# A change to a kernel

A Trainium2 kernel in Tile. Each change is traced through the code before it is run; then its result is given, and at the end why.

## The inputs

From the reference program:

~~~python
D_MODEL = 1024
BATCH = 1
SEQ = 512
DEPTH = 1
HEAD_DIM = 64
N_FOX_HEADS = 8
N_NSA_HEADS = 8
N_NSA_KV = 2
NSA_GROUP = N_NSA_HEADS // N_NSA_KV
FOX_WIDTH = N_FOX_HEADS * HEAD_DIM
NSA_WIDTH = N_NSA_HEADS * HEAD_DIM
MIX_WIDTH = FOX_WIDTH + NSA_WIDTH
KV_WIDTH = N_NSA_KV * HEAD_DIM
CMP_LEN = 32
CMP_STRIDE = 16
CMP_HIDDEN = 256
SEL_LEN = 64
SEL_TOPK = 16
WINDOW = 512
Q_BLOCK = 128
SEL_Q_BLOCK = 64
D_FF = 4 * D_MODEL
ROPE_THETA = 10000.0
EPS = 1e-6
NEG = -1e30
FORCE_BONUS = 1e4
IN_SIZES = [FOX_WIDTH, FOX_WIDTH, FOX_WIDTH, N_FOX_HEADS,
            NSA_WIDTH,
            KV_WIDTH, KV_WIDTH,
            KV_WIDTH, KV_WIDTH,
            KV_WIDTH, KV_WIDTH,
            3 * N_NSA_HEADS]
N_IN = sum(IN_SIZES)
kernel_name = "hymba_fox_nsa_hybrid_layer"
_drawn_inputs = setup_inputs
def setup_inputs(seed: int = 0) -> dict:
    key = jax.random.key(seed)
    ks = jax.random.split(key, 24)
    nrm = lambda k, shape, fan: jax.random.normal(k, shape, jnp.float32) * (fan ** -0.5)
    gain = lambda k, shape: 1.0 + 0.02 * jax.random.normal(k, shape, jnp.float32)
    small = lambda k, shape: 0.01 * jax.random.normal(k, shape, jnp.float32)
    L = DEPTH
    return {
        "x": jax.random.normal(ks[0], (BATCH, SEQ, D_MODEL), jnp.float32),
        "g_attn": gain(ks[1], (L, D_MODEL)),
        "w_in": nrm(ks[2], (L, D_MODEL, N_IN), D_MODEL),
        "b_f": jax.random.uniform(ks[3], (L, N_FOX_HEADS), jnp.float32, 1.0, 5.0),
        "b_gate": small(ks[4], (L, 3 * N_NSA_HEADS)),
        "cmpk_pe": 0.1 * jax.random.normal(ks[5], (L, CMP_LEN, HEAD_DIM), jnp.float32),
        "cmpk_w1": nrm(ks[6], (L, CMP_LEN * HEAD_DIM, CMP_HIDDEN), CMP_LEN * HEAD_DIM),
        "cmpk_b1": small(ks[7], (L, CMP_HIDDEN)),
        "cmpk_w2": nrm(ks[8], (L, CMP_HIDDEN, HEAD_DIM), CMP_HIDDEN),
        "cmpk_b2": small(ks[9], (L, HEAD_DIM)),
        "cmpv_pe": 0.1 * jax.random.normal(ks[10], (L, CMP_LEN, HEAD_DIM), jnp.float32),
        "cmpv_w1": nrm(ks[11], (L, CMP_LEN * HEAD_DIM, CMP_HIDDEN), CMP_LEN * HEAD_DIM),
        "cmpv_b1": small(ks[12], (L, CMP_HIDDEN)),
        "cmpv_w2": nrm(ks[13], (L, CMP_HIDDEN, HEAD_DIM), CMP_HIDDEN),
        "cmpv_b2": small(ks[14], (L, HEAD_DIM)),
        "g_fox": gain(ks[15], (L, FOX_WIDTH)),
        "g_nsa": gain(ks[16], (L, NSA_WIDTH)),
        "w_out": nrm(ks[17], (L, MIX_WIDTH, D_MODEL), MIX_WIDTH),
        "g_mlp": gain(ks[18], (L, D_MODEL)),
        "w_up": nrm(ks[19], (L, D_MODEL, D_FF), D_MODEL),
        "w_down": nrm(ks[20], (L, D_FF, D_MODEL), D_FF),
        "g_final": gain(ks[21], (D_MODEL,)),
    }
def setup_inputs(seed=0):
    import zlib
    import numpy as np
    out = dict(_drawn_inputs(seed))
    spreads = {}
    factors = {'b_gate': 22.968,
     'cmpk_pe': 4.236,
     'cmpk_b1': 29.959,
     'cmpk_b2': 22.641,
     'cmpv_b1': 7.964,
     'cmpv_b2': 4.281,
     'g_fox': 70.728,
     'g_nsa': 72.661,
     'g_mlp': 14.045,
     'g_final': 21.904}
    for name, (base, spread) in spreads.items():
        noise = np.random.default_rng([zlib.crc32(name.encode()), seed]).standard_normal(out[name].shape)
        drawn = base * np.exp(spread * noise) if base else spread * noise
        out[name] = __import__('jax').numpy.asarray(drawn.astype(out[name].dtype))
    for name, factor in factors.items():
        out[name] = (out[name] * factor).astype(out[name].dtype)
    return out
~~~

## The kernel

This version passes the check below. Parts that the changes do not touch are left out, as marked.

~~~python
import math
from collections import deque
from contextlib import ExitStack
import numpy as np
import concourse.bass as bass
import concourse.tile as tile
from concourse import mybir
F32 = mybir.dt.float32
F32R = mybir.dt.float32r
AF = mybir.ActivationFunctionType
ALU = mybir.AluOpType
P = 128
D = 1024
S = 512
NT = 4
NK = 8
DH = 64
NSTK = 20
NWARM = 10
ON_POOL = {5, 8, 11, 14, 17} | set(range(22, 34))
BIG = 1e30
EPS = 1e-6
GELU_C = math.sqrt(2.0 / math.pi)
C_GA, C_GM, C_GF, C_GN, C_BFG, C_PEK, C_PEV, C_SEL = 0, 8, 16, 20, 24, 25, 41, 57
C_ID = 72
C_MASK = C_ID + 128
C_MC = C_MASK + 512
C_CQ = C_MC + 128
C_CK = C_CQ + 512
C_CC = C_CK + 512
C_B1 = C_CC + 128
C_B2 = C_B1 + 512
C_W2 = C_B2 + 128
C_END = C_W2 + 256
def hybrid_layer(tc, x, xT, wp, wfg, cst, gfin, out):
    nc = tc.nc
    uid = [0]
    def nm(s):
        uid[0] += 1
        return f"{s}_{uid[0]}"
    def f32(ap):
        return ap.bitcast(F32)
    stacks = {}
    def open_pool(name, side, **kw):
        stacks[name] = ExitStack()
        return stacks[name].enter_context(tc.tile_pool(name=name, bufs=1, side=side, reuse_waits="tile", **kw))
    def close_pool(*names):
        for n in names:
            stacks.pop(n).close()
    order = tc.manual_schedule(engines={mybir.EngineType.PE})
    order.__enter__()
    nc.scalar.preload_act_table_set("natural_log_exp_and_others")
# ... lines 53 to 59 left out
    psp = psum.enter_context(tc.tile_pool(name="psp", bufs=1, space=bass.MemoryType.PSUM))
    n_banks = {"S": 2, "T": 2, "O": 2, "acc": 2}
    def stk(n, dt=F32R):
        return pp.tile([P, S], dt, tag="stk", name=nm(n), bufs=NSTK)
    def big(n, dt=F32R):
        return xp.tile([P, 8, S], dt, tag="big", name=nm(n), bufs=2)
    def t6(n, shape, dt=F32):
        return atp.tile(shape, dt, tag="t6", name=nm(n), bufs=4)
    def t8(n, dt=F32R):
        return atp.tile([P, 4, S], dt, tag="t8", name=nm(n), bufs=2)
    def w2k(n, dt=F32):
        return atp.tile([P, S], dt, tag="w2", name=nm(n), bufs=4)
    def bank(tag):
        return psp.tile([P, 512], F32, tag=tag, name=nm(tag), bufs=n_banks[tag])
    def sub(eng, o, a, b):
        eng.tensor_tensor(o, a, b, op=ALU.subtract)
    next_piece = [0]
    class Ring:
        def __init__(self, pool, nh, nr):
            self.pool, self.nh, self.nr, self.queue = pool, nh, nr, deque()
        def load(self, parts=1, before=None):
            i = next_piece[0]
            next_piece[0] += 1
            raw = self.pool.tile([P, 1024], F32, tag="wr", name=nm("wr"), bufs=self.nr)
            hi = self.pool.tile([P, 1024], F32R, tag="wh", name=nm("wh"), bufs=self.nh)
            lo = self.pool.tile([P, 1024], F32R, tag="wl", name=nm("wl"), bufs=self.nh)
            for k in range(parts):
                if before is not None:
                    before(k)
                c = slice(k * 1024 // parts, (k + 1) * 1024 // parts)
                nc.sync.dma_start(raw[:, c], wp[i, :, c])
                nc.scalar.activation(hi[:, c], raw[:, c], AF.Copy)
                sub(nc.gpsimd if i in ON_POOL else nc.vector, lo[:, c], raw[:, c], f32(hi[:, c]))
            return hi, lo
        def piece(self):
            if not self.queue:
                self.ahead()
            return self.queue.popleft()
        def ahead(self, n=1):
            for _ in range(n):
                self.queue.append(self.load())
    ring = Ring(rp, 3, 2)
    def mm3(ps, lh, ll, rh, rl, first, last):
        nc.tensor.matmul(ps, lh, rh, start=first, stop=False)
        nc.tensor.matmul(ps, ll, rh, start=False, stop=False)
        nc.tensor.matmul(ps, lh, rl, start=False, stop=last)
    def rsqrt(ss, scale, n, rname):
        v = cp.tile([P, n], F32, tag=f"rv{n}", name=nm("rv"), bufs=2)
        r = cp.tile([P, n], F32, tag=rname, name=nm(rname))
        t = cp.tile([P, n], F32, tag=f"rt{n}", name=nm("rt"), bufs=2)
        nc.vector.tensor_scalar(v, ss, scale, EPS, op0=ALU.mult, op1=ALU.add)
        nc.scalar.activation(t, v, AF.Ln)
        nc.scalar.activation(r, t, AF.Exp, scale=-0.5)
        nc.vector.tensor_mul(t, r, r)
        nc.vector.tensor_mul(t, t, v)
        nc.vector.tensor_scalar(t, t, -0.5, 1.5, op0=ALU.mult, op1=ALU.add)
        nc.vector.tensor_mul(r, r, t)
        return r
    warm = w2k("warm")[:, 0:P]
    nc.gpsimd.memset(warm, 0.0)
    ps = bank("acc")
    for _ in range(NWARM):
        nc.tensor.matmul(ps[:, 0:P], warm, warm, start=True, stop=True)
    c1 = cp.tile([P, C_ID], F32, name="c1")
# ... lines 124 to 127 left out
    pek, pev = c1[:, C_PEK:C_PEK + 16], c1[:, C_PEV:C_PEV + 16]
    xh, xl = big("xh"), big("xl")
    def load_x(k0, n):
        raw = t6("xr", [P, 2, S])
        nc.sync.dma_start(raw[:, 0:n, :], xT[:, k0:k0 + n, :])
        for k in range(n):
            kt = k0 + k
            nc.scalar.activation(xh[:, kt, :], raw[:, k, :], AF.Copy, scale=ga[:, kt:kt + 1])
            nc.vector.scalar_tensor_tensor(xl[:, kt, :], raw[:, k, :], ga[:, kt:kt + 1], f32(xh[:, kt, :]),
                                           op0=ALU.mult, op1=ALU.subtract)
    def natural_group(tags, first=False, between=None):
        banks = [bank(t) for t in tags]
        for m in range(4):
            if first and m == 0:
                wh, wl = ring.load(parts=2, before=lambda k: load_x(k, 1))
            else:
                if first:
                    load_x(2 * m, 2)
                wh, wl = ring.piece()
            if not first:
                ring.ahead()
            for k in range(2):
                kt = 2 * m + k
                for tb in range(NT):
                    tok = slice(tb * P, tb * P + P)
                    cols = slice(k * 512, k * 512 + 512)
                    mm3(banks[tb], xh[:, kt, tok], xl[:, kt, tok], wh[:, cols], wl[:, cols], kt == 0, kt == 7)
            if between is not None:
                between(m)
        return banks
    def trans_unit(ps, wh, wl, m, kts=range(NK)):
        for kt in kts:
            cols = slice(kt * m, kt * m + m)
            mm3(ps, wh[:, cols], wl[:, cols], xh[:, kt, :], xl[:, kt, :], kt == 0, kt == 7)
    q_banks = natural_group(["S", "S", "O", "O"], first=True)
    c2 = cp.tile([P, C_CQ - C_ID], F32, name="c2")
# ... lines 164 to 169 left out
    ssx = cp.tile([P, NT], F32, name="ssx")
    for tb in range(NT):
# ... lines 172 to 175 left out
    rb = xp.tile([P, S], F32, name="rb")
# ... lines 177 to 181 left out
    def rope(outt, ps, tab, tb, nh, dup=False):
# ... lines 183 to 193 left out
        nc.gpsimd.tensor_tensor(outt, t1, t2, op=ALU.add)
    def q_stack(A, B, src, eng=None):
        nc.scalar.activation(A[0:64, :], src[0:64, :], AF.Copy)
        nc.scalar.activation(B[64:128, :], src[64:128, :], AF.Copy)
        sub(eng or nc.vector, A[64:128, :], src[0:64, :], f32(A[0:64, :]))
        sub(eng or nc.vector, B[0:64, :], src[64:128, :], f32(B[64:128, :]))
    qn = t8("qn", F32).rearrange("p t (h d) -> p t h d", d=64)
    for tb in range(NT):
        rope(qn[:, tb], q_banks[tb], cq, tb, 8)
    QS = [stk("qs") for h in range(8)]
    def norm_row():
        ps = bank("T")
        for tb in range(NT):
            nc.tensor.transpose(ps[:, tb * P:tb * P + P], r1[:, tb:tb + 1].to_broadcast([P, P]), ident)
        nc.scalar.activation(rb, ps, AF.Copy)
    c3 = t6("c3", [P, C_END - C_CC])
    nc.sync.dma_start(c3, cst[:, C_CC:C_END])
    def cc(a, n):
        return c3[:, a - C_CC:a - C_CC + n]
    raw = rp.tile([P, 1024], F32, tag="wr", name=nm("wr"), bufs=2)[:, 0:256].rearrange("p (k c) -> p k c", k=NK)
# ... lines 214 to 217 left out
    XX = []
# ... lines 219 to 221 left out
        ps = bank(("acc", "T")[i])
# ... lines 223 to 233 left out
    def q_trans(m):
        for pr in (2 * m, 2 * m + 1):
            ps = bank("T")
            for tb in range(NT):
                nc.tensor.transpose(ps[:, tb * P:tb * P + P], qn[:, tb, 2 * pr:2 * pr + 2, :].rearrange("p h d -> p (h d)"), ident)
            q_stack(QS[2 * pr], QS[2 * pr + 1], ps)
    psfg = bank("acc")
    for kt in range(NK):
# ... lines 242 to 249 left out
    nc.scalar.activation(zl, zfg, AF.Exp, scale=-1.0)
    gt = cp.tile([P, NT, 24], F32, name="gt")
    def gate_trans():
        pg = bank("S")
        for tb in range(NT):
            nc.tensor.transpose(pg[:, tb * 32:tb * 32 + 32], zl[:, tb * P:tb * P + P], ident[0:32, 0:32])
        pgv = pg[:, 0:128].rearrange("p (t j) -> p t j", t=NT)
        nc.vector.tensor_scalar(gt, pgv[:, :, 8:32], 1e38, 1.0, op0=ALU.min, op1=ALU.add)
        nc.vector.reciprocal(gt, gt)
    cs = cp.tile([64, S], F32R, name="cs")
    az = w2k("az")[0:8, :]
    ones = cp.tile([8, 1], F32, name="ones")
# ... lines 262 to 264 left out
    nc.scalar.activation(az, az, AF.Exp, scale=-1.0)
    nc.scalar.activation(az, az, AF.Ln, bias=1.0)
    nc.vector.scalar_tensor_tensor(az, zf, 0.0, az, op0=ALU.min, op1=ALU.subtract)
    cf = w2k("cf")[0:64, :]
    nc.gpsimd.memset(cf, 0.0)
    nc.vector.tensor_tensor_scan(out=cf[0:8, :], data0=ones.to_broadcast([8, S]), data1=az, initial=0.0, op0=ALU.mult, op1=ALU.add)
    nc.scalar.activation(cs, cf, AF.Copy)
    nc.vector.tensor_sub(cs[32:40, :], cf[0:8, :], f32(cs[0:8, :]))
    hbu = stk("hbu", F32)
    hb, hu = hbu[:, 0:256], hbu[:, 256:512]
    def cmp_in(which):
# ... lines 276 to 278 left out
        t = XX[which]
        nc.gpsimd.memset(xf[:, :, :, 31:32], 0.0)
        for g in range(2):
            src = bass.AP(tensor=t.tensor, offset=t[:, g, 0:1].offset, ap=[list(t.ap[0]), [1, 16], [8, 31]])
            nc.vector.tensor_tensor(xf[:, :, g, 0:31], src, pe.unsqueeze(2).to_broadcast([P, 16, 31]), op=ALU.add)
        xv = xf.rearrange("p l g n -> p l (g n)")
        nc.scalar.activation(ch[:, :, 0:64], xv, AF.Copy)
        sub(nc.vector, ch[:, :, 64:128], xv, f32(ch[:, :, 0:64]))
        return ch
    CH = [cmp_in(0)]
    cbank = {}
    def cmp_first(m):
        which = m // 2
        if m % 2 == 0:
            cbank[which] = bank("acc")
        ps = cbank[which][:, 0:256]
        for a in range(2):
            wh, wl = ring.piece()
            ring.ahead()
            for k in range(4):
                kt = 8 * (m % 2) + 4 * a + k
# ... lines 300 to 302 left out
        if m % 2 == 1:
            hs = hb[64 * which:64 * which + 64, :]
            t = w2k("hl")[0:64, 0:256]
            nc.scalar.activation(t, ps[64:128, :], AF.Copy)
            nc.vector.tensor_tensor(t, ps[0:64, :], t, op=ALU.add)
            nc.vector.tensor_tensor(hs, t, cc(C_B1 + 256 * which, 256)[0:64, :], op=ALU.add)
    def with_kv(m):
        if m < 2:
            q_trans(m)
        if m == 1:
            CH.append(cmp_in(1))
        cmp_first(m)
    kv_banks = natural_group(["S", "S", "O", "O"], between=with_kv)
    kn = t8("kn", F32).rearrange("p t (h a d) -> p t h a d", a=2, d=64)
    VN = pp.tile([P, NT, 4, P], F32R, name="VN")
    for tb in range(NT):
        rope(kn[:, tb], kv_banks[tb], ck, tb, 4, dup=True)
        v = kv_banks[tb][:, 256:512].rearrange("p (h d) -> p h d", d=64)
        nc.scalar.activation(VN[:, tb, :, 0:64], v, AF.Copy, scale=r1[:, tb:tb + 1])
        nc.vector.scalar_tensor_tensor(VN[:, tb, :, 64:128], v, r1[:, tb:tb + 1], f32(VN[:, tb, :, 0:64]),
                                       op0=ALU.mult, op1=ALU.subtract)
    nc.vector.tensor_mul(hu, hb, hb)
    nc.vector.scalar_tensor_tensor(hu, hu, 1.0 / 0.044715, hb, op0=ALU.add, op1=ALU.mult)
    nc.scalar.activation(hu, hu, AF.Exp, scale=-2.0 * GELU_C * 0.044715)
    nc.vector.tensor_scalar(hu, hu, 1e38, 1.0, op0=ALU.min, op1=ALU.add)
    nc.vector.reciprocal(hu, hu)
    nc.vector.tensor_mul(hb, hb, hu)
    w2hl = stk("w2hl").rearrange("p (a k d) -> p a k d", a=2, k=4)
    w2h, w2l = w2hl[:, 0], w2hl[:, 1]
    w2v = cc(C_W2, 256).rearrange("p (k d) -> p k d", k=4)
    nc.scalar.activation(w2h, w2v, AF.Copy)
    sub(nc.gpsimd, w2l, w2v, f32(w2h))
    KC = pp.tile([P, 2, 64], F32R, name="KC")
    VC = pp.tile([P, 2, P], F32R, name="VC")
    hh = pp.tile([P, 2, 64], F32R, name="hh")
    hl = pp.tile([P, 2, 64], F32R, name="hl")
    vhh, vhl = [stk(n).rearrange("p (k g h n) -> p k g h n", k=2, g=2, h=4) for n in ("vhh", "vhl")]
    cmps = {}
    def cmp_hidden():
        pt = bank("S")
        for k in range(2):
            nc.tensor.transpose(pt[:, P * k:P * k + P], hb[:, P * k:P * k + P], ident)
        ptv = pt[:, 0:256].rearrange("p (k w j) -> p k w j", k=2, w=2)
        nc.scalar.activation(hh, ptv[:, :, 0, :], AF.Copy)
        nc.vector.tensor_sub(hl, ptv[:, :, 0, :], f32(hh))
        for k in range(2):
            v = ptv[:, k, 1, :].rearrange("p (g n) -> p g n", g=2).unsqueeze(2).to_broadcast([P, 2, 4, 32])
            nc.scalar.activation(vhh[:, k], v, AF.Copy)
            nc.vector.tensor_sub(vhl[:, k], v, f32(vhh[:, k]))
    def cmp_second():
        pk = bank("S")
        for k in range(2):
            mm3(pk[0:64, 0:64], hh[:, k, :], hl[:, k, :], w2h[:, k, :], w2l[:, k, :], k == 0, k == 1)
        for g in range(2):
            for k in range(2):
                mm3(pk[:, 64 + 64 * g:128 + 64 * g], vhh[:, k, g].rearrange("p h n -> p (h n)"),
                    vhl[:, k, g].rearrange("p h n -> p (h n)"), w2h[:, 2 + k, :], w2l[:, 2 + k, :], k == 0, k == 1)
        kt_ = w2k("kcn")
        kc, kr, k2 = [kt_[0:64, 64 * i:64 * i + 64] for i in range(3)]
        kd = kt_[0:64, 256:384].rearrange("p (a d) -> p a d", a=2)
        vf = kt_[:, 384:512].rearrange("p (g d) -> p g d", g=2)
        nc.vector.tensor_tensor(kc, pk[0:64, 0:64], cc(C_B2, 64)[0:64, :], op=ALU.add)
        nc.vector.tensor_tensor(vf, pk[:, 64:192].rearrange("p (g d) -> p g d", g=2),
                                cc(C_B2 + 64, 64).unsqueeze(1).to_broadcast([P, 2, 64]), op=ALU.add)
        tab = cc(C_CC, 128)[0:64, :]
        nc.vector.tensor_mul(kr, kc, tab[:, 0:64])
        nc.vector.tensor_mul(k2[:, 0:32], kc[:, 32:64], tab[:, 64:96])
        nc.vector.tensor_mul(k2[:, 32:64], kc[:, 0:32], tab[:, 96:128])
        nc.vector.tensor_tensor(kd, kr.unsqueeze(1).to_broadcast([64, 2, 64]), k2.unsqueeze(1).to_broadcast([64, 2, 64]), op=ALU.add)
        nc.scalar.activation(VC[:, :, 0:64], vf, AF.Copy)
        nc.vector.tensor_sub(VC[:, :, 64:128], vf, f32(VC[:, :, 0:64]))
        cmps["kd"] = kd
    def cmp_keys():
        pt2 = bank("S")
        nc.tensor.transpose(pt2[:, 0:64], cmps["kd"].rearrange("p a d -> p (a d)"), ident[0:64, 0:64])
        pv = pt2[:, 0:64].rearrange("p (g n) -> p g n", g=2)
        nc.scalar.activation(KC[:, :, 0:32], pv, AF.Copy)
        nc.vector.tensor_sub(KC[:, :, 32:64], pv, f32(KC[:, :, 0:32]))
    KH = [stk("kh") for i in range(4)]
    KL = [stk("kl") for i in range(4)]
    def k_trans(i):
        ps = bank("S")
        for tb in range(NT):
            nc.tensor.transpose(ps[:, tb * P:tb * P + P], kn[:, tb, i].rearrange("p a d -> p (a d)"), ident)
        nc.scalar.activation(KH[i], ps, AF.Copy)
        nc.vector.tensor_sub(KL[i], ps, f32(KH[i]))
    def with_vf(m):
        if m == 1:
            gate_trans()
            cmp_hidden()
        if m == 2:
            cmp_second()
            k_trans(0)
            k_trans(1)
        if m == 3:
            cmp_keys()
            k_trans(2)
            k_trans(3)
    VF = fvp.tile([P, NT, 8, P], F32R, name="VF")
    vf_banks = natural_group(["T", "T", "acc", "acc"], between=with_vf)
    for tb in (3, 0, 1, 2):
        v = vf_banks[tb].rearrange("p (h d) -> p h d", d=64)
        nc.scalar.activation(VF[:, tb, :, 0:64], v, AF.Copy, scale=r1[:, tb:tb + 1])
        nc.vector.scalar_tensor_tensor(VF[:, tb, :, 64:128], v, r1[:, tb:tb + 1], f32(VF[:, tb, :, 0:64]),
                                       op0=ALU.mult, op1=ALU.subtract)
    def cmp_scores(g):
        pc = []
        for qq in range(2):
            ps = bank("S")
            for a in range(2):
                qb = 2 * qq + a
                for h in range(4):
                    c = (a * 4 + h) * 64
                    nc.tensor.matmul(ps[:, c:c + 64], QS[4 * g + h][:, qb * P:qb * P + P], KC[:, g, :],
                                     start=True, stop=True)
            pv = ps.rearrange("p (a h j n) -> p a h j n", a=2, h=4, j=2)
            s = w2k("cs")[:, 0:256].rearrange("p (a h n) -> p a h n", a=2, h=4)
            for a in range(2):
                nc.vector.tensor_tensor(s[:, a], pv[:, a, :, 0, :], mc[:, 2 * qq + a, :].unsqueeze(1).to_broadcast([P, 4, 32]), op=ALU.add)
                nc.vector.tensor_tensor(s[:, a], pv[:, a, :, 1, :], s[:, a], op=ALU.add)
            m = cp.tile([P, 8], F32, tag="cm", name=nm("cm"), bufs=2)
            sv = s.rearrange("p a h n -> p (a h) n")
            nc.vector.tensor_reduce(m, sv, axis=mybir.AxisListType.X, op=ALU.min)
            nc.vector.tensor_scalar(m, m, 1e20, None, op0=ALU.min)
            nc.vector.tensor_tensor(sv, sv, m.unsqueeze(2).to_broadcast([P, 8, 32]), op=ALU.subtract)
            nc.scalar.activation(s, s, AF.Exp, scale=-1.0)
            pc.append((s, sv, m))
        return pc
    def cmp_norm(g, pc):
        for qq, (s, sv, m) in enumerate(pc):
            nc.vector.tensor_reduce(m, sv, axis=mybir.AxisListType.X, op=ALU.add)
            nc.vector.tensor_scalar(m, m, 0.5, None, op0=ALU.max)
            nc.vector.reciprocal(m, m)
            gv = gt[:, 2 * qq:2 * qq + 2, 12 * g:12 * g + 12].rearrange("p a (h c) -> p a h c", c=3)[:, :, :, 0]
            mv = m.rearrange("p (a h) -> p a h", a=2)
            nc.vector.tensor_tensor(mv, mv, gv, op=ALU.mult)
            nc.vector.tensor_tensor(sv, sv, m.unsqueeze(2).to_broadcast([P, 8, 32]), op=ALU.mult)
    def cmp_trans(pc):
        pt = bank("T")
        for qb in range(NT):
            nc.tensor.transpose(pt[:, qb * P:qb * P + P], pc[qb // 2][0][:, qb % 2].rearrange("p h n -> p (h n)"), ident)
        ch = stk("pch")
        cl = stk("pcl")
        nc.scalar.activation(ch, pt, AF.Copy)
        nc.vector.tensor_sub(cl, pt, f32(ch))
        return ch, cl
    cmp_p, cmp_t, o_bank = {}, {}, {}
    class Job:
        def __init__(self, q, kh, kl, v, bias, gate):
            self.q, self.q2, self.kh, self.kl, self.v, self.bias, self.gate = q, q, kh, kl, v, bias, gate
        def score(self, i):
            w = P * (i + 1)
            if i == 0:
                self.ps, self.p, self.st = [], [], []
            if i != 1:
                self.sb = bank("S")
            ps = self.sb[:, P:P + w] if i == 1 else self.sb[:, 0:w]
            qs = slice(i * P, i * P + P)
            nc.tensor.matmul(ps, self.q[:, qs], self.kh[:, 0:w], start=True, stop=False)
            nc.tensor.matmul(ps, self.q2[:, qs], self.kl[:, 0:w], start=False, stop=True)
            self.ps.append(ps)
        def soft(self, i):
            self.p.append(atp.tile([P, P * (i + 1)], F32, tag=f"sp{i}", name=nm("sp"), bufs=2))
            self.st.append(atp.tile([P, 3], F32, tag="st", name=nm("st"), bufs=16))
            m, den = self.st[i][:, 0:1], self.st[i][:, 1:2]
            nc.vector.tensor_tensor_reduce(out=self.p[i], in0=self.ps[i], in1=self.bias(i), scale=1.0, scalar=1e35,
                                           op0=ALU.add, op1=ALU.min, accum_out=m)
            nc.scalar.activation(self.p[i], self.p[i], AF.Exp, bias=m, scale=-1.0, accum_out=den)
        def norm(self, i):
            den, rs = self.st[i][:, 1:2], self.st[i][:, 2:3]
            nc.vector.reciprocal(rs, den)
            g = 1.0 if self.gate is None else self.gate(i)
            nc.gpsimd.tensor_scalar(self.p[i], self.p[i], rs, g, op0=ALU.mult, op1=ALU.mult)
        def trans(self, i):
            if i == 0:
                self.th = t6("pth", [P, 13 * P], F32R)
                self.tl = t6("ptl", [P, 13 * P], F32R)
                self.pt = []
            n = i + 1
            if i != 1:
                self.tb = bank("T")
            pt = self.tb[:, P:3 * P] if i == 1 else self.tb[:, 0:P * n]
            for j in range(n):
                nc.tensor.transpose(pt[:, j * P:j * P + P], self.p[i][:, j * P:j * P + P], ident)
            self.pt.append(pt.rearrange("p (n c) -> p n c", n=n))
        def blocks(self, t, i):
            if i == 0:
                return t[:, 0:P].unsqueeze(1)
            return bass.AP(tensor=t.tensor, offset=t[:, i * P:i * P + 1].offset,
                           ap=[list(t.ap[0]), [3 * P, i + 1], [1, P]])
        def hi(self, i):
            nc.scalar.activation(self.blocks(self.th, i), self.pt[i], AF.Copy)
        def lo(self, i):
            sub(nc.vector, self.blocks(self.tl, i), self.pt[i], self.blocks(f32(self.th[:, :]), i))
        def pv(self, o, part, first, last):
            t = (self.th, self.tl)[part]
            for j in range(NT):
                nc.tensor.matmul(o[:, j * P:S], self.v(j), t[:, 4 * j * P:(3 * j + NT) * P],
                                 start=first and part == 0 and j == 0, stop=last and part == 1 and j == NT - 1)
    class Out:
        def __init__(self, y, g):
            self.y, self.g, self.acc = y, g, None
        def copy(self, h, o):
            self.t = w2k("ot")[0:64, :]
            nc.scalar.activation(self.t, o[64:128, :], AF.Copy)
        def add(self, h, o):
            if h % 2 == 0:
                self.o = w2k("oo")
            r = slice(64 * (h % 2), 64 * (h % 2) + 64)
            nc.vector.tensor_tensor(self.o[r, :], o[0:64, :], self.t, op=ALU.add)
        def pair(self, h):
            pr = h // 2
            g = self.g[:, pr:pr + 1]
            nc.scalar.activation(self.y[0][:, pr, :], self.o, AF.Copy, scale=g)
            t = w2k("sq")
            nc.scalar.activation(t, self.o, AF.Square)
            nc.vector.scalar_tensor_tensor(self.y[1][:, pr, :], self.o, g, f32(self.y[0][:, pr, :]),
                                           op0=ALU.mult, op1=ALU.subtract)
            if self.acc is not None:
                (nc.vector if pr == 3 else nc.gpsimd).tensor_tensor(t, t, self.acc, op=ALU.add)
            self.acc = t
        def head(self, h, o):
            self.copy(h, o)
            self.add(h, o)
            if h % 2 == 1:
                self.pair(h)
        def r(self, rname):
            ps = bank("T")
            for tb in range(NT):
                nc.tensor.matmul(ps[:, 2 * tb:2 * tb + 2], self.acc[:, tb * P:tb * P + P], onesc, start=True, stop=True)
            return rsqrt(ps[:, 0:8].rearrange("p (t a) -> p t a", a=2)[:, :, 0], 1.0 / 512, NT, rname)
    onesc = cp.tile([P, 2], F32, name="onesc")
    nc.gpsimd.memset(onesc, 1.0)
    nsa = Out([t8("yTn", F32R) for _ in range(2)], gn)
    TQ, TK = {}, {}
    later = []
    def pair_unit(i):
        w = ring.piece()
        ps = bank("acc")
        for kt in range(NK):
            trans_unit(ps, *w, P, (kt,))
            if kt == 4:
                ring.ahead()
            if kt == NK - 1:
                pr = i // 2
                if i % 2:
                    TK[pr] = stk("tk", F32)
                    nc.vector.tensor_tensor(TK[pr], ps, rb, op=ALU.mult)
                else:
                    t, hi = stk("tq"), stk("tqh")
                    TQ[pr] = hi, t
                    nc.vector.scalar_tensor_tensor(f32(t), ps, -0.125, rb, op0=ALU.mult, op1=ALU.mult)
                    nc.scalar.activation(hi, f32(t), AF.Copy)
                    later.append((t, hi))
            yield
    nbias = [maskn[:, 384 - P * i:512] for i in range(NT)]
    jobs = []
    for h in range(8):
        for br in range(2):
            kv = 2 * br + h // 4
            def gate(i, h=h, br=br):
                return gt[:, i, 3 * h + 1 + br:3 * h + 2 + br]
            jobs.append(Job(QS[h], KH[kv], KL[kv], lambda j, kv=kv: VN[:, j, kv, :],
                            lambda i: nbias[i], gate))
    fst, fc = {}, {}
    class FoxJob(Job):
        def __init__(self, h):
            self.h, self.gate, self.bias = h, None, lambda i: nbias[i]
            self.v = lambda j: VF[:, j, h, :]
        def prep(self):
            r, o = slice(0, 64), slice(64, 128)
            if self.h % 2:
                r, o = o, r
            hi, lo = TQ[self.h // 2]
            tk = TK[self.h // 2]
            self.q, self.kh = stk("fq"), stk("fk")
            self.q2, self.kl = F2[self.h % 2]
            nc.sync.dma_start(f32(self.q[r, :]), f32(hi[r, :]))
            nc.sync.dma_start(f32(self.q[o, :]), f32(lo[r, :]))
            nc.sync.dma_start(f32(self.q2[r, :]), f32(hi[r, :]))
            nc.scalar.activation(self.kh[r, :], tk[r, :], AF.Copy)
            nc.sync.dma_start(f32(self.kh[o, :]), f32(self.kh[r, :]))
            sub(nc.gpsimd, self.kl[r, :], tk[r, :], f32(self.kh[r, :]))
            for k in range(2):
                nc.sync.dma_start(f32(self.kl[o.start + k:o.start + k + 1, :]), f32(cs[32 * k + self.h:32 * k + self.h + 1, :]))
    jobs += [FoxJob(h) for h in range(8)]
    F2 = [[pp.tile([P, S], F32R, name=f"f2{n}{p}") for n in "qk"] for p in range(2)]
    t = w2k("f2c")
    nc.gpsimd.memset(t, 0.0)
    for p in range(2):
        o = slice(64 - 64 * p, 128 - 64 * p)
        nc.scalar.activation(F2[p][1][o, :], t[o, :], AF.Copy)
    for p in range(2):
        o = 64 - 64 * p
        nc.gpsimd.memset(t[o:o + 2, :], 1.0)
        nc.scalar.activation(F2[p][0][o:o + 64, :], t[o:o + 64, :], AF.Copy)
    def wout_unit(ps, y, w, kts, tok, half):
        for kt in kts:
            wh, wl = w[kt // 2]
            cols = slice(512 * (kt % 2), 512 * (kt % 2) + 512)
            mm3(ps, y[0][:, kt, tok], y[1][:, kt, tok], wh[:, cols], wl[:, cols], kt == 0, kt == 3)
    def tokens(tb):
        return slice(tb * P, tb * P + P)
    NJ = 16
    def nsa_units():
        for u in range(8):
            half, tb = u // 4, u % 4
            if tb == 0:
                w = [ring.piece() for _ in range(2)]
            ps = bank("acc")
            for kt in range(4):
                wout_unit(ps, nsa.y, w, (kt,), tokens(tb), half)
                if kt == 3:
                    xr = fc["xr"][:, tb, 512 * half:512 * half + 512]
                    nc.vector.scalar_tensor_tensor(xr, ps, fc["rn"][:, tb:tb + 1], xr, op0=ALU.mult, op1=ALU.add)
                yield
    def all_units():
        for i in range(8):
            yield from pair_unit(i)
        yield from nsa_units()
    units = all_units()
    def fill(n=1):
        for _ in range(n):
            next(units, None)
    heads = []
    def finish(h):
        g = h // 4
        r = slice(32 * (h % 4), 32 * (h % 4) + 32)
        for k in range(2):
            nc.tensor.matmul(o_bank[h], VC[r, g, :], cmp_t[g][k][r, :], start=False, stop=k == 1,
                             tile_position=(32 * (h % 4), 0))
        heads.append((nsa, h, o_bank[h]))
    def pv(s, part):
        if s >= NJ:
            if part == 0:
                o_bank[s] = bank("O")
            jobs[s].pv(o_bank[s], part, True, True)
            if part == 1:
                heads.append((fc["fox"], s - NJ, o_bank[s]))
            return
        h = s // 2
        if s % 2 == 0 and part == 0:
            o_bank[h] = bank("O")
        jobs[s].pv(o_bank[h], part, s % 2 == 0, False)
        if s % 2 == 1 and part == 1:
            finish(h)
    n = len(jobs)
    everything = tc.manual_schedule(engines={mybir.EngineType.DVE, mybir.EngineType.Activation, mybir.EngineType.Pool})
    everything.__enter__()
    for s in range(n + 1):
        new = jobs[s] if s < n else None
        old = jobs[s - 1] if s > 0 else None
        ready, heads[:] = list(heads), []
        if s == NJ:
            fc["xr"] = big("xr", F32).rearrange("p (t a) s -> p t (a s)", t=NT)
            nc.sync.dma_start(fc["xr"], x.rearrange("(t p) d -> p t d", p=P))
        if s == NJ + 1:
            y = big("yTf")
            fc["fox"] = Out([y[:, 0:4, :], y[:, 4:8, :]], gf)
        for to, h, o in ready:
            to.copy(h, o)
        if new:
            new.score(0)
            new.score(1)
            new.soft(0)
            new.soft(1)
            new.score(2)
            new.soft(2)
        for to, h, o in ready:
            to.add(h, o)
        fill()
        if new:
            new.norm(0)
            new.norm(1)
        if old:
            old.trans(0)
            old.trans(1)
            old.hi(0)
            old.hi(1)
        if new:
            new.score(3)
            new.soft(3)
        fill()
        if old:
            old.lo(0)
            old.lo(1)
        if s in (1, 9):
            cmp_norm(s // 8, cmp_p[s // 8])
        if new:
            new.norm(2)
        if old:
            old.trans(2)
            old.hi(2)
        for to, h, o in ready:
            if h % 2:
                to.pair(h)
        if s >= 2:
            pv(s - 2, 0)
        if old:
            old.lo(2)
        if new:
            new.norm(3)
        if s == NJ + 2:
            fc["rn"] = nsa.r("rn")
        if NJ - 1 <= s < NJ + 7:
            jobs[s + 1].prep()
        fill()
        if s not in (1, 3, 5, 7, 8, 9, 11):
            fill()
        if old:
            old.trans(3)
            old.hi(3)
        if s >= 2:
            pv(s - 2, 1)
        if old:
            old.lo(3)
        for t, hi in later:
            sub(nc.vector, t, f32(t), f32(hi))
        later.clear()
        if s in (0, 8):
            cmp_p[s // 8] = cmp_scores(s // 8)
        if s in (1, 9):
            cmp_t[s // 8] = cmp_trans(cmp_p[s // 8])
    fox = fc["fox"]
    for to, h, o in heads:
        to.head(h, o)
    heads.clear()
    everything.__exit__(None, None, None)
    wf = [ring.piece() for _ in range(2)]
    fill(4)
    banks = [bank(t) for t in ("S", "S", "acc", "acc")]
    for c in range(12):
        if c == 3:
            pv(n - 1, 0)
        if c == 5:
            pv(n - 1, 1)
            fc["fox"].head(7, o_bank[n - 1])
        wout_unit(banks[c % 4], fox.y, wf, (c // 4,), tokens(c % 4), 0)
    close_pool("att", "foxv")
    hp = open_pool("hp", "right")
    h1 = hp.tile([P, NT, D], F32, name="h1")
    ssh = cp.tile([P, NT, 2], F32, name="ssh")
    up = open_pool("up", "right")
    uh = up.tile([P, NK, S], F32R, name="uh")
    ul = up.tile([P, NK, S], F32R, name="ul")
    def wout_evac(ps, tb, half):
        cols = slice(512 * half, 512 * half + 512)
        nc.vector.scalar_tensor_tensor(h1[:, tb, cols], ps, rf[:, tb:tb + 1], fc["xr"][:, tb, cols], op0=ALU.mult, op1=ALU.add)
        jk = up.tile([P, S], F32, tag="jk", name=nm("jk"), bufs=2)
        nc.scalar.activation(jk, h1[:, tb, cols], AF.Square, accum_out=ssh[:, tb, half:half + 1])
    def mlp_in(kt):
        ps = bank("T")
        for tb in range(NT):
            nc.tensor.transpose(ps[:, tb * P:tb * P + P], h1[:, tb, kt * P:kt * P + P], ident)
        nc.scalar.activation(uh[:, kt, :], ps, AF.Copy, scale=gm[:, kt:kt + 1])
        nc.vector.scalar_tensor_tensor(ul[:, kt, :], ps, gm[:, kt:kt + 1], f32(uh[:, kt, :]),
                                       op0=ALU.mult, op1=ALU.subtract)
    def up_mm(ps, w, kts):
        for kt in kts:
            cols = slice(kt * P, kt * P + P)
            mm3(ps, w[0][:, cols], w[1][:, cols], uh[:, kt, :], ul[:, kt, :], kt == 0, kt == 7)
    for tb in range(NT):
        wout_unit(banks[tb], fox.y, wf, (3,), tokens(tb), 0)
    wf = [ring.piece() for _ in range(2)]
    for tb in range(NT):
        ps = bank("OOTS"[tb])
        wout_unit(ps, fox.y, wf, range(4), tokens(tb), 1)
        if tb == 0:
            rf = fox.r("rf")
# ... lines 772 to 779 left out
    early = []
    for i, t in enumerate(("acc", "acc", "S")):
        w = ring.piece()
        ps = bank(t)
        early.append((w, ps))
        for kt in range(4):
            up_mm(ps, w, (kt,))
            if i == 0 or (i == 1 and kt == 1):
                mlp_in(min(4 + kt, 7)) if i == 0 and kt < 4 else None
    close_pool("xs", "pp")
    r2p = open_pool("ring2", "left")
    mp = open_pool("mp", "left")
    ring2 = Ring(r2p, 6, 3)
    def mlp_piece():
        return (ring if next_piece[0] % 9 < 3 else ring2).piece()
    ssum = cp.tile([P, NT], F32, name="ssum")
    nc.vector.tensor_tensor(ssum, ssh[:, :, 0], ssh[:, :, 1], op=ALU.add)
    r2 = rsqrt(ssum, 1.0 / D, NT, "r2")
    r2s = cp.tile([P, NT], F32, name="r2s")
    nc.vector.tensor_mul(r2s, r2, r2)
    gfb = mp.tile([P, D], F32, name="gfb")
    nc.sync.dma_start(gfb, gfin.to_broadcast([P, D]))
    sso = cp.tile([P, NT, 2], F32, name="sso")
    ss1 = cp.tile([P, NT], F32, name="ss1")
    tags = ["S", "O", "T", "acc"]
    un = [0]
    def nbank():
        un[0] += 1
        return bank(tags[un[0] % 4])
    for e in range(8):
        ah = mp.tile([P, 4, S], F32R, tag="ah", name=nm("ah"), bufs=2)
        al = mp.tile([P, 4, S], F32R, tag="al", name=nm("al"), bufs=2)
        for f in range(4):
            if early:
                w, ps = early.pop(0)
                up_mm(ps, w, range(4, NK))
            else:
                w, ps = mlp_piece(), nbank()
                up_mm(ps, w, range(NK))
            t = mp.tile([P, S], F32, tag="mt", name=nm("mt"), bufs=2)
            a = mp.tile([P, S], F32, tag="ma", name=nm("ma"), bufs=2)
            nc.scalar.activation(t, ps, AF.Relu)
            nc.scalar.activation(ah[:, f, :], t, AF.Square)
            nc.gpsimd.tensor_tensor(a, t, t, op=ALU.mult)
            nc.vector.tensor_sub(al[:, f, :], a, f32(ah[:, f, :]))
        wd = [mlp_piece() for _ in range(4)]
        for tb in range(NT):
            pss = [nbank() for _ in range(2)]
            tok = tokens(tb)
            for fs in ((0, 1, 2), (3,)) if tb == 0 else ((0, 1, 2, 3),):
                for half in range(2):
                    cols = slice(512 * half, 512 * half + 512)
                    for f in fs:
                        mm3(pss[half], ah[:, f, tok], al[:, f, tok], wd[f][0][:, cols], wd[f][1][:, cols], f == 0, f == 3)
            for half in range(2):
                ps = pss[half]
                cols = slice(512 * half, 512 * half + 512)
                nc.vector.scalar_tensor_tensor(h1[:, tb, cols], ps, r2s[:, tb:tb + 1], h1[:, tb, cols],
                                               op0=ALU.mult, op1=ALU.add)
                if e == 7:
                    jo = mp.tile([P, S], F32, tag="mt", name=nm("jo"), bufs=2)
                    nc.scalar.activation(jo, h1[:, tb, cols], AF.Square, accum_out=sso[:, tb, half:half + 1])
            if e == 7:
                nc.vector.tensor_tensor(ss1[:, tb:tb + 1], sso[:, tb, 0:1], sso[:, tb, 1:2], op=ALU.add)
                r3 = rsqrt(ss1[:, tb:tb + 1], 1.0 / D, 1, f"r3{tb}")
                for half in range(2):
                    cols = slice(512 * half, 512 * half + 512)
                    ob = mp.tile([P, S], F32, tag="ob", name=nm("ob"), bufs=4)
                    nc.vector.scalar_tensor_tensor(ob, h1[:, tb, cols], r3, gfb[:, cols], op0=ALU.mult, op1=ALU.mult)
                    nc.sync.dma_start(out[tb * P:tb * P + P, cols], ob)
    order.__exit__(None, None, None)
    psum.close()
    close_pool("up", "hp", "ringA", "mp", "ring2", "cp")
def _pieces(w_in, w1k, w1v, w_out, w_up, w_down):
# ... lines 854 to 856 left out
    def kmajor(w):
        n = w.shape[1]
        k = 1024 // n
        return [w[m * k * P:(m + 1) * k * P].reshape(k, P, n).transpose(1, 0, 2).reshape(P, k * n)
                for m in range(w.shape[0] // (k * P))]
    kv = np.concatenate([cols["ks"], cols["kw"], cols["vs"], cols["vw"]], 1)
    ps = kmajor(cols["qn"]) + kmajor(cols["kc"]) + kmajor(cols["vc"])
# ... lines 864 to 866 left out
    ps += kmajor(cols["vf"])
    for pr in range(4):
        for n in ("qf", "kf"):
            ps += kmajor(cols[n][:, pr * P:pr * P + P])
# ... lines 871 to 898 left out
    def tab(pos):
        ang = pos.astype(np.float32)[:, None] * inv[None, :]
        co, si = np.cos(ang), np.sin(ang)
        return np.concatenate([co, co, -si, si], 1).astype(np.float32)
# ... lines 903 to 917 left out
def _arrays(i):
    x = np.ascontiguousarray(i["x"][0])
    wp, wfg = _pieces(i["w_in"][0], i["cmpk_w1"][0], i["cmpv_w1"][0], i["w_out"][0], i["w_up"][0], i["w_down"][0])
    return {
        "x_d": x,
        "xT_d": np.ascontiguousarray(x.T.reshape(NK, P, S).transpose(1, 0, 2)),
        "wp_d": wp,
        "wfg_d": wfg,
        "cst_d": _consts(i),
        "gfin_d": np.ascontiguousarray(i["g_final"].reshape(1, D)),
    }
def kernel(**inputs):
    import concourse.bacc as bacc
    from concourse.bass_utils import run_bass_kernel_spmd
    arrays = _arrays({k: np.asarray(v) for k, v in inputs.items()})
    nc = bacc.Bacc("TRN2", target_bir_lowering=False, num_devices=1)
    args = [nc.dram_tensor(k, a.shape, F32, kind="ExternalInput").ap() for k, a in arrays.items()]
    o = nc.dram_tensor("out_d", (S, D), F32, kind="ExternalOutput").ap()
    with tile.TileContext(nc) as tc:
        hybrid_layer(tc, *args, o)
    r = run_bass_kernel_spmd(nc, [arrays], core_ids=[0])
    return r.results[0]["out_d"].reshape(1, S, D)
~~~

## The check

Each version is built for the chip and then run in the instruction-level simulator with its race detector on. The run must end, and the outputs must be finite and agree with the reference within bounds. A version can fail by a data race, a semaphore race, a deadlock, NaN or inf, wrong values, a read of memory that it has not written, or a refusal by the build. The simulator fills memory that was never written with NaN and refuses most reads of bytes that still belong to an earlier tile. Tile gives a tile its slot at its first write; tiles of one tag take their slots in the order in which the code first writes them, while other ready work may be reordered; a deadlock over slots is found when the kernel is built. The race detector takes semaphore waits and drains, with what follows from them, as order. Queue order serves between TensorE's matmuls and transposes, except in the row-tile case below; on another engine it does not order a compute instruction's write after an earlier compute instruction's read, whatever the distance. It also counts as data races, when nothing orders them, two engines on one PSUM bank and 32-partition quadrant, reads included; two matmuls from different row tiles of one tiling mode into one bank and quadrant; and two Pool instructions in which different Q7 cores both read or both write the same 16 partitions, the cores being counted from each operand's start partition. A wait on an engine's compute instruction covers its earlier compute instructions. Most reads of SBUF or PSUM bytes last written under another tensor's name are refused, padding included.

## Change 1, to the kernel above

~~~diff
--- before.py
+++ after.py
@@ -17,7 +17,7 @@
 DH = 64
 NSTK = 20
 NWARM = 10
-ON_POOL = {5, 8, 11, 14, 17} | set(range(22, 34))
+ON_POOL = {5, 8, 11, 14, 17} | set(range(22, 32))
 BIG = 1e30
 EPS = 1e-6
 GELU_C = math.sqrt(2.0 / math.pi)
@@ -408,7 +408,7 @@
     def cmp_scores(g):
         pc = []
         for qq in range(2):
-            ps = bank("S")
+            ps = bank(("acc", "O")[qq])
             for a in range(2):
                 qb = 2 * qq + a
                 for h in range(4):
@@ -513,13 +513,15 @@
         def pair(self, h):
             pr = h // 2
             g = self.g[:, pr:pr + 1]
-            nc.scalar.activation(self.y[0][:, pr, :], self.o, AF.Copy, scale=g)
             t = w2k("sq")
             nc.scalar.activation(t, self.o, AF.Square)
+            if pr == 3:
+                nc.vector.tensor_tensor(t, t, self.acc, op=ALU.add)
+            nc.scalar.activation(self.y[0][:, pr, :], self.o, AF.Copy, scale=g)
             nc.vector.scalar_tensor_tensor(self.y[1][:, pr, :], self.o, g, f32(self.y[0][:, pr, :]),
                                            op0=ALU.mult, op1=ALU.subtract)
-            if self.acc is not None:
-                (nc.vector if pr == 3 else nc.gpsimd).tensor_tensor(t, t, self.acc, op=ALU.add)
+            if 0 < pr < 3:
+                nc.gpsimd.tensor_tensor(t, t, self.acc, op=ALU.add)
             self.acc = t
         def head(self, h, o):
             self.copy(h, o)
@@ -605,13 +607,16 @@
         return slice(tb * P, tb * P + P)
     NJ = 16
     def nsa_units():
+        w = [ring.piece() for _ in range(2)]
         for u in range(8):
             half, tb = u // 4, u % 4
-            if tb == 0:
+            if u == 4:
                 w = [ring.piece() for _ in range(2)]
             ps = bank("acc")
             for kt in range(4):
                 wout_unit(ps, nsa.y, w, (kt,), tokens(tb), half)
+                if (tb, kt) in ((1, 0), (3, 1)):
+                    ring.ahead()
                 if kt == 3:
                     xr = fc["xr"][:, tb, 512 * half:512 * half + 512]
                     nc.vector.scalar_tensor_tensor(xr, ps, fc["rn"][:, tb:tb + 1], xr, op0=ALU.mult, op1=ALU.add)
@@ -647,7 +652,8 @@
         if s % 2 == 1 and part == 1:
             finish(h)
     n = len(jobs)
-    everything = tc.manual_schedule(engines={mybir.EngineType.DVE, mybir.EngineType.Activation, mybir.EngineType.Pool})
+    everything = tc.manual_schedule(engines={mybir.EngineType.DVE, mybir.EngineType.Activation, mybir.EngineType.Pool,
+                                               mybir.EngineType.SP})
     everything.__enter__()
     for s in range(n + 1):
         new = jobs[s] if s < n else None
@@ -671,9 +677,6 @@
         for to, h, o in ready:
             to.add(h, o)
         fill()
-        if new:
-            new.norm(0)
-            new.norm(1)
         if old:
             old.trans(0)
             old.trans(1)
@@ -682,32 +685,31 @@
         if new:
             new.score(3)
             new.soft(3)
-        fill()
+        if NJ - 1 <= s < NJ + 7:
+            jobs[s + 1].prep()
         if old:
             old.lo(0)
             old.lo(1)
-        if s in (1, 9):
-            cmp_norm(s // 8, cmp_p[s // 8])
         if new:
-            new.norm(2)
+            new.norm(0)
+            new.norm(1)
+        fill()
         if old:
             old.trans(2)
             old.hi(2)
-        for to, h, o in ready:
-            if h % 2:
-                to.pair(h)
         if s >= 2:
             pv(s - 2, 0)
         if old:
             old.lo(2)
+        for to, h, o in ready:
+            if h % 2:
+                to.pair(h)
         if new:
-            new.norm(3)
+            new.norm(2)
+        fill()
         if s == NJ + 2:
             fc["rn"] = nsa.r("rn")
-        if NJ - 1 <= s < NJ + 7:
-            jobs[s + 1].prep()
-        fill()
-        if s not in (1, 3, 5, 7, 8, 9, 11):
+        if s not in (1, 2, 3, 5, 7, 8, 9, 11):
             fill()
         if old:
             old.trans(3)
@@ -716,12 +718,16 @@
             pv(s - 2, 1)
         if old:
             old.lo(3)
+        if new:
+            new.norm(3)
         for t, hi in later:
             sub(nc.vector, t, f32(t), f32(hi))
         later.clear()
         if s in (0, 8):
             cmp_p[s // 8] = cmp_scores(s // 8)
         if s in (1, 9):
+            cmp_norm(s // 8, cmp_p[s // 8])
+        if s in (2, 10):
             cmp_t[s // 8] = cmp_trans(cmp_p[s // 8])
     fox = fc["fox"]
     for to, h, o in heads:
~~~

### Trace

**Step 1. The hunks in order.**
- `ON_POOL` ends at 31 instead of 33: the `lo` subtractions of pieces 32 and 33 move from Pool to DVE.
- `cmp_scores` takes its two banks from tags "acc" and "O" instead of "S".
- `Out.pair` issues the Square first; the add for `pr == 3` moves earlier on DVE. Tag "w2" is touched.
- `nsa_units` takes its first pieces at the generator's start and calls `ring.ahead()` at (1,0) and (3,1).
- The manual schedule of the main loop also covers SP.
- In the loop, `norm`, `prep`, `pair` and `fill` move, and one `fill` is dropped at s = 2.
- `cmp_norm` moves to the end of s = 1 and 9. `cmp_trans` moves from the end of s = 1, 9 to the end of s = 2, 10. Tags "w2", "T" and "stk" are touched.

**Step 2. ON_POOL.** `sub(nc.gpsimd if i in ON_POOL else nc.vector, lo[:, c], raw[:, c], f32(hi[:, c]))` names SBUF operands only. All start at partition 0, so both engines may run it, and the dataflow is unchanged.

**Step 3. Banks of `cmp_scores`.** Does an "O" bank stay free? At s = 0 no `o_bank` is allocated yet; the first comes at s = 2, from `pv(0, 0)`. At s = 8, `pv(6, 0)` allocates `o_bank[3]`. The other slot was `o_bank[2]`, finished at s = 7 and read by `copy` and `add` early in s = 8. The scores take that slot after those reads. The next request is `o_bank[4]` at s = 10, by when the scores' DVE reads have been issued at the end of s = 8.

Tag "acc" has two slots. The pair generator holds one accumulation open at a time and the scores take the other. Each matmul of the scores is a complete group in its own 64 columns, written before it is read. No shortage comes from these two tags.

**Step 4. `Out.pair`.** For pr = 0, `self.acc` becomes `t` with no add. For pr = 1 and 2 the Pool add reads the old `acc`. For pr = 3 the DVE add follows the Square and precedes the second `y` write. The sum of squares covers the same four terms. A tile named `sq` therefore remains live from one pair to the next, which matters below.

**Step 5. `prep` and `fill`.** `prep` for jobs[16] runs at s = 15 and needs `TQ[0]` and `TK[0]`, made by pair units 0 and 1, that is 16 fills. Each trip has three or four fills after the change, so far more than 16 precede it.

For jobs[22] at s = 21, pair 3 needs 64 fills. Each trip has three unconditional or conditional fills: one after `add`, one before `trans(2)`, one after `norm(2)`, plus one outside the listed s. Trips 0 to 15 give at least 48 + 8 = 56, and trips 16 and 17 add 8 more, so 64 is reached in time. The keys exist when read.

**Step 6. When `cmp_t` is read.** `finish(h)` runs when `s - 2` is odd and part is 1, so at s = 2h + 3. Head 0 reads `cmp_t[0]` at s = 3; it is set at the end of s = 2. Head 4 reads `cmp_t[1]` at s = 11; it is set at the end of s = 10. No key is missing and `cmp_norm` at the end of s = 9 precedes the transposes.

**Step 7. How long do the score tiles hold "w2"?** `w2k` gives `bufs=4`, shared by `cs`, `ot`, `oo` and `sq`. `cmp_scores` makes two `cs` tiles, and their last reader is the transpose in `cmp_trans`: `nc.tensor.transpose(pt[:, qb * P:qb * P + P], pc[qb // 2][0]...`.

For group 0 they live from s = 0 to s = 2. The first ready head is head 0, finished at s = 3 and ready at s = 4. No other "w2" tile is wanted meanwhile.

For group 1, run s = 6 to 10:
- s = 6: head 1 is ready. `pair(1)` writes `sq`, and `self.acc = t` keeps it: slot one.
- s = 8: head 2 is ready. `copy` writes `ot`; `add` writes a new `oo` since `h % 2 == 0`, then `ot` is free. `oo` stays until head 3's pair: slot two.
- End of s = 8: `cmp_scores(1)` writes two `cs` tiles: slots three and four.
- s = 9: no head is ready, as `finish` last ran at s = 7. `cmp_norm(1)` rewrites the `cs` tiles in place and frees nothing.
- s = 10: head 3, finished at s = 9, is ready. `to.copy` runs first: `self.t = w2k("ot")[0:64, :]`, a fifth live tile.

Formerly `cmp_trans` closed s = 9, which freed the `cs` pair before this copy. Now it closes s = 10.

**Step 8. Can any of the four slots free without that copy?**
- The `sq` in `self.acc` is last read by the Pool add of `pair(3)`, whose `t` is a new "w2" tile first written after `ot`.
- `oo` must first receive head 3's half through `add`, which reads `self.t`, the blocked `ot`; its readers come in `pair(3)`.
- The `cs` tiles need the transposes at the end of s = 10.

Can TensorE reach those transposes first? PE is under `order`, so its queue follows the code; Activation, DVE and Pool are under `everything`. Activation is stopped at `copy`, so none of its later instructions of s = 10 may go ahead. On PE, `trans(0)` and `trans(1)` share one "T" bank and `trans(2)` takes the second. `trans(3)` asks for a third, which needs the first bank released by `old.hi(0)` and `old.hi(1)`, Activation instructions behind the copy, and by `old.lo`, DVE work behind the blocked `add`. PE therefore stops at `trans(3)`, ahead of `cmp_trans`.

The cycle is: `ot` waits for `cs`, `cs` waits for the transposes, these wait behind `trans(3)`, which waits for `hi(0)`, which is behind the write of `ot`. Nothing printed breaks it, and no choice of ready work avoids it, because each link is a fixed engine order or a slot.

**Step 9. Remaining places.** Under SP ordering, `prep` DMAs wait on Activation copies issued before them; ring loads are issued in code order. `nsa_units` first pulls pieces at fill 65, and each `ahead` adds one piece that the next half pops. Two are queued by u = 3, so u = 4 pops exactly those. After u = 7 two more are queued for `wf`. Both calls keep piece order. These places all come after s = 10, so they cannot be the first failure.

**Step 10. Weighing.** The banks, the order of `cmp_t`, and the moved `prep` close. The slots of "w2" do not: at s = 10 five tiles are needed from four slots, and the release lies behind the waiting instruction on every schedule. The forecast is a deadlock over slots, which the build should find before any value is computed.

Verdict before the run: it deadlocks (chance of passing: 3 in 100).

### Result

The version deadlocked.

~~~text
DeadlockException: Deadlock detected!
Tile wr_490_2386 (needed by I-2389, InstDMACopy from kernel.py::90) is waiting for a slot of tag 'wr' of pool 'ringA' (bufs=2); all of that tag's slots are held by wr_397_1993, wr_450_2210.
Tile ot_379_1919 (needed by I-1920, InstActivation from kernel.py::507) is waiting for a slot of tag 'w2' of pool 'att' (bufs=4); all of that tag's slots are held by cs_356_1800, cs_359_1819, oo_342_1727, sq_312_1597.
Tile T_400_1999 (needed by I-2000, InstMatmult from kernel.py::486) is waiting for a slot of tag 'T' of pool 'psp' (bufs=2); all of that tag's slots are held by T_390_1947, T_394_1969.
If the tiles on a line above must be live at the same time, raise bufs= for their tag or give some of them another tag.
  line 942, in kernel: with tile.TileContext(nc) as tc:
~~~

## Trying a fix

Steps 7 and 8 found this: ot_379 waits for a "w2" slot under cs_356, cs_359, oo_342 and sq_312, and T_400 and wr_490 stall behind it. One repair is to issue the cs tiles' transposes ahead of that copy; the start of trips 2 and 10 keeps the later cmp_trans.

~~~diff
--- before.py
+++ after.py
@@ -660,5 +660,5 @@
         old = jobs[s - 1] if s > 0 else None
         ready, heads[:] = list(heads), []
-        if s == NJ:
+        if s == NJ + 2:
             fc["xr"] = big("xr", F32).rearrange("p (t a) s -> p t (a s)", t=NT)
             nc.sync.dma_start(fc["xr"], x.rearrange("(t p) d -> p t d", p=P))
@@ -666,4 +666,6 @@
             y = big("yTf")
             fc["fox"] = Out([y[:, 0:4, :], y[:, 4:8, :]], gf)
+        if s in (2, 10):
+            cmp_t[s // 8] = cmp_trans(cmp_p[s // 8])
         for to, h, o in ready:
             to.copy(h, o)
@@ -728,6 +730,4 @@
         if s in (1, 9):
             cmp_norm(s // 8, cmp_p[s // 8])
-        if s in (2, 10):
-            cmp_t[s // 8] = cmp_trans(cmp_p[s // 8])
     fox = fc["fox"]
     for to, h, o in heads:
~~~

The transposes now precede ot, so both cs slots free; their "T" bank waits only for trip 9. A hidden fault is mended too: SP in code order puts the xr load of s = 16 before prep of jobs[17], yet its "big" slot frees at fill 64, in trip 17, behind that job's scores. At s = 18 it still precedes fill 68, its first reader. The slot counts of "stk" and the ring are the remaining risk. Chance of passing: 85 in 100.

The patched version passed the check.

The run confirms the freed "w2" slots: the build completes and the patched version passes, though it was not run on a chip. The patch cures the fault. The `xr` hunk was not tested alone, so the second cycle stays unproven; that load now stands two trips later in the code, though its slot could not free before fill 64 in trip 17 in either place. "keeps the later cmp_trans" is false: no instruction stands between the end of trip 1 or 9 and the new place, so that delay is given up.

## Why change 1 failed

The rule comes from the message and the code: a slot's last reader has to be issued ahead of any instruction whose wait for that slot holds the reader back. In the earlier kernel `cmp_trans` closed s = 9, before head 3's `copy`, and that protected these lines.

The second cycle, read from the code, falls under the same rule: here the SP queue and the data that job 17's scores need hold the last reader back. With SP ordered, a DMA that waits for a slot holds back all DMAs behind it, so it must not stand ahead of a DMA for which the slot's last reader, or an instruction before that reader on its ordered engine, has to wait. Before the change SP was not ordered, and the `prep` loads could pass the waiting `xr` load.

On a chip. The build stops while the instructions are being ordered, so no program exists and nothing reaches a chip.

The trace in hindsight. The forecast was right, by the real cause. Steps 7 and 8 decided it, and their count and chain match the message.

Step 9 errs twice. "After u = 7 two more are queued for `wf`" is false: 25 trips give 75 + 17 = 92 fills, so `wf` is taken before u = 7 and only one piece is queued. "These places all come after s = 10" is false of ring loads: `ring.ahead()` first runs in the loop at fill 5, in s = 1.

The same step passes over the `xr` DMA under SP ordering, so Step 10's claim that the moved `prep` closes does not hold either by the code: job 17's DMAs stand behind a load that waits for fill 64, in s = 17. The failing build stopped earlier, and the patched version moves that load, so neither run settles this point.

To carry over. When a change moves a tile's last reader to a later trip under a manual engine order, count that tag's live tiles at every first write in between. If the count exceeds `bufs`, check whether the releasing instruction sits behind the waiting one. When a DMA queue becomes ordered too, make the same check for each load that waits for a slot.
